# A change to a kernel

A Trainium2 kernel in raw Bass. Each change is traced through the code before it is run; then its result is given, and at the end why.

## The inputs

From the reference program:

~~~python
D_MODEL = 1024
BATCH = 1
SEQ = 512
DEPTH = 2
D_ATTN = 512
ATTN_HEADS = 4
ATTN_QK_DIM = 64
ATTN_V_DIM = 128
Q_BLOCK = 128
REL_BUCKETS = 32
REL_MAX_DISTANCE = 128
SUBLN_EPS = 1e-5
D_HYENA = 512
HYENA_ORDER = 2
HYENA_SHORT_CONV = 3
N_DIRS = 2
FILTER_BANDS = 16
FILTER_EMB = 2 * FILTER_BANDS + 1
FILTER_WIDTH = 64
FAST_DECAY_PCT = 0.3
SLOW_DECAY_PCT = 1.5
DECAY_TARGET = 1e-2
NORM_EPS = 1e-6
FILTER_CH = N_DIRS * HYENA_ORDER * D_HYENA
W_IN_COLS = 4 * D_ATTN + 4 * D_HYENA + 2 * D_MODEL
GDN_HEADS = 4
GDN_DK = 128
GDN_DV = 128
GDN_CHUNK = 64
CONV_K = 4
MLA_HEADS = 8
MLA_Q_LORA = 384
MLA_KV_LORA = 256
MLA_NOPE = 128
MLA_ROPE = 64
MLA_DV = 128
ROPE_THETA = 10000.0
LRU_WIDTH = 512
LRU_BLOCKS = 8
LRU_BW = LRU_WIDTH // LRU_BLOCKS
RG_C = 8.0
RMS_EPS = 1e-6
L2_EPS = 1e-6
GDN_WIDTH = GDN_HEADS * GDN_DV
MLA_WIDTH = MLA_HEADS * MLA_DV
MIX_WIDTH = GDN_WIDTH + MLA_WIDTH + LRU_WIDTH
MLA_QK = MLA_NOPE + MLA_ROPE
IN_WIDTH = sum(IN_SPLITS)
def setup_inputs(seed=0):
    out = dict(first_inputs(seed))
    for name, value in second_inputs(seed + 1).items():
        if name != "x":
            out[name + "_2"] = value
    return out
def setup_inputs(seed=0):
    import zlib
    import numpy as np
    out = dict(_drawn_inputs(seed))
    spreads = {}
    factors = {'conv_b': 6.359,
     'flt_b1': 3.507,
     'flt_b2': 2.712,
     'flt_freq': 8.0,
     'norm_gain_2': 8.0,
     'gdn_out_norm_2': 8.0,
     'mla_q_norm_2': 8.0,
     'mla_kv_norm_2': 8.0,
     'lru_conv_b_2': 4.9,
     'lru_b_r_2': 27.911,
     'lru_b_i_2': 8.0,
     'final_norm_2': 26.775}
    for name, (base, spread) in spreads.items():
        noise = np.random.default_rng([zlib.crc32(name.encode()), seed]).standard_normal(out[name].shape)
        drawn = base * np.exp(spread * noise) if base else spread * noise
        out[name] = __import__('jax').numpy.asarray(drawn.astype(out[name].dtype))
    for name, factor in factors.items():
        out[name] = (out[name] * factor).astype(out[name].dtype)
    return out
~~~

## The kernel

This version passes the check below. Parts that the changes do not touch are left out, as marked.

~~~python
import math
from contextlib import ExitStack
import numpy as np
import concourse.bass as bass
from concourse import mybir
ALU = mybir.AluOpType
ACT = mybir.ActivationFunctionType
AX = mybir.AxisListType
F32 = mybir.dt.float32
F32R = mybir.dt.float32r
P = 128
S = 512
D = 1024
KT = D // P
NT = S // P
DEPTH = 2
# ... lines 17 to 45 left out
SPLIT = ("u", "q", "k", "v", "za", "zh", "gh", "ga", "lx", "gc", "gba", "lz", "mq", "mkv", "gz", "mz",
         "wo", "wo2")
PARTS = {"A0": 0, "M0": 1, "A1": 2, "M1": 3, "B0": 4, "V0": 5, "B1": 6, "V1": 7}
LATE_PARTS = {"M0": 0, "M1": 1, "V0": 2, "V1": 3}
def columns(parts):
    at, n = {}, 0
    for name, k in parts:
        at[name] = n
        n += k
    return at, n
# ... lines 56 to 61 left out
FILTERS_AFTER = {5: (0, (0, 1)), 6: (0, (2, 3)), 9: (1, (0, 1)), 10: (1, (2, 3))}
SPECTRUM_AFTER = 8
BESIDE_HYENA = {
    (0, "ut"): [("q", 0)], (0, "us"): [("q", j) for j in range(1, 4)] + [("k", j) for j in range(4)] + [("v", 0)],
    (0, "iy"): [("v", 1)], (1, "ut"): [],
    (1, "us"): [("v", 2), ("v", 3)] + [("za", j) for j in range(4)] + [("zh", 0), ("zh", 1)],
}
BESIDE_ATTENTION = [[("gh", n)] if n < KT else [("ph", n - KT)] for n in range(H * NT)]
BESIDE_LATENT = [[] for _ in range(MH * NT)]
for _h in range(1, MH):
    BESIDE_LATENT[NT * _h] = [("mz", _h - 1)]
for _h, _n in enumerate((10, 18, 22, 26)):
    BESIDE_LATENT[_n] = [("gz", _h)]
BESIDE_STATE = [[("kn", n)] if n < 4 else [("vv", n - 4)] for n in range(NC_)]
TURN_AT = {1: "vN", 2: "kN"}
BEFORE_HEAD_NORM = [(1,), (2,), (3, 4), (5,), (6, 7)]
def psum_plan():
    jobs = [("ss", "A0")] + [("bias", h, half) for h in range(H) for half in range(2)]
    def transform(kind, l, o):
        return [(kind, l, o, n) for n in range(8)]
    for l in range(DEPTH):
        jobs += [("ss", f"A{l}")] if l else []
        for j in range(12):
            jobs += [("mlp", l, j // 2)] if j in (0, 2, 4) else []
            jobs += [("u", l, j)]
            turn, tbs = FILTERS_AFTER.get(j, (0, ()))
            jobs += [("flt", l, turn, tb, d) for tb in tbs for d in range(DIRS)]
            jobs += transform("fs", l, 0) if j == SPECTRUM_AFTER else []
        for o in range(ORDERS):
            jobs += [("ut", l, o, tb) for tb in range(4)] + [(g, l, j) for g, j in BESIDE_HYENA[o, "ut"]]
            jobs += transform("fs", l, 1) if o == 0 else []
            jobs += transform("us", l, o) + [(g, l, j) for g, j in BESIDE_HYENA[o, "us"]]
            jobs += [("iy", l, o, ct) for ct in range(4)]
            jobs += [(g, l, j) for g, j in BESIDE_HYENA[o, "iy"]] if o == 0 else []
        jobs += [("vt", l, j) for j in range(4)] + [("zh", l, j) for j in range(2, 4)]
        todo = [(h, i) for h in range(H) for i in range(NT)]
        for n, (h, i) in enumerate(todo):
            if n == 0:
                jobs += [("s", l, h, i, 0), ("s", l, h, i, 1)]
            if n + 1 < len(todo):
                jobs += [("s", l, *todo[n + 1], 0), ("s", l, *todo[n + 1], 1)]
            jobs += [(g, l, j) for g, j in BESIDE_ATTENTION[n]]
            jobs += [("wt", l, h, i)] + ([("o", l, h - 1)] if i == 0 and h else [])
        jobs += [("ga", l, 0), ("o", l, H - 1)]
        for h in range(H):
            jobs += [("ga", l, j) for j in BEFORE_HEAD_NORM[h]] + [("os", l, h)]
        jobs += [("ga", l, j) for j in BEFORE_HEAD_NORM[H]]
        jobs += [(g, l, j) for g in ("pa", "wo") for j in range(KT)] + [("ps", l)]
    for l in range(DEPTH):
        jobs += [("ss", f"B{l}")] + [("lx", l, j) for j in range(4)] + [("gc", l, j) for j in range(4)]
        jobs += [("lg", l, j, gate) for j in range(4) for gate in range(2)]
        jobs += [("gc", l, j) for j in range(4, 8)] + [("gba", l)] + [("gc", l, j) for j in range(8, 12)]
        jobs += [("lz", l, j) for j in range(4)] + [("l2", l, 0), ("mq", l, 0), ("l2", l, 1), ("mq", l, 1), ("mq", l, 2)]
        jobs += [("lb", l, j) for j in range(8)] + [("gN", l)]
        jobs += [("gB", l, h, 1) for h in range(H)] + [("mkv", l, 0)]
        jobs += [("gB", l, h, 0) for h in range(H)] + [("mkv", l, 1), ("mkv", l, 2)]
        jobs += [(g, l, tt) for g in ("kk", "qk") for tt in range(NT)]
        jobs += [("qs", l), ("ks", l)] + [("X0", l, tt) for tt in range(NT)]
        for n in range(1, len(LEVELS)):
            jobs += [("P", l, n, tt) for tt in range(NT)] + ([("qr", l, n - 3)] if n >= 3 else [])
            jobs += [(TURN_AT[n], l, tt) for tt in range(NT)] if n in TURN_AT else []
            jobs += [(g, l, n, tt) for tt in range(NT) for g in (("dXT", "dX") if n < len(LEVELS) - 1 else ("dXT",))]
        jobs += [("qr", l, 3)] + [(g, l, tt) for tt in range(NT) for g in ("w", "u_")]
        for ck in range(NC_):
            jobs += [("vn", l, ck), ("qn", l, ck), ("oc", l, ck)] + ([("su", l, ck)] if ck < NC_ - 1 else [])
            jobs += [(g, l, j) for g, j in BESIDE_STATE[ck]]
        jobs += [("kn", l, h) for h in range(4, MH)] + [("on", l)]
        jobs += [("vv", l, h) for h in range(4, MH)] + [("nb", l, h) for h in range(H)]
        todo = [(h, i) for h in range(MH) for i in range(NT)]
        for n, (h, i) in enumerate(todo):
            jobs += ([("ms", l, h, i), ("ms", l, *todo[1])] if n == 0 else [])
            jobs += ([("ms", l, *todo[n + 2])] if n + 2 < len(todo) else [])
            jobs += [(g, l, j) for g, j in BESIDE_LATENT[n]]
            jobs += [("mt", l, h, i)] + ([("mo", l, h - 1)] if i == 0 and h else [])
        jobs += [("mo", l, MH - 1)]
        jobs += [("mz", l, MH - 1)] + [("wo2", l, j) for j in range(KT)]
    return jobs + [("ss", "F")]
def weight_chunks():
    split, direct = [], []
    per = {"pa": 2, "ph": 2, "qr": 2, "qn": 2, "kn": 2, "vv": 2}
# ... lines 142 to 148 stand in the diff
            direct.append((job, (g, l, n + per[g] - 1)))
    return split, direct
# ... lines 151 to 157 stand in the diff
        todo.append((-5 if n < 2 else at[direct[n - 2][1]] + 0.2, "direct", n))
    for l in range(DEPTH):
        todo += [(at["flt", l, 0, 3, 1] + 0.3, "filter weights", l), (at["u", l, 9] + 0.3, "park", l),
                 (at["iy", l, 0, 3] + 0.3, "unpark", l),
                 (at["iy", l, 1, 3] + 0.3, "bias", l), (at["os", l, H - 1] + 0.3, "x in", f"A{l}"),
                 (at["ps", l] + 0.3, "x out", f"A{l}"), (at["mo", l, MH - 1] + 0.4, "x in", f"B{l}")]
        if l:
            todo += [(at["os", l - 1, H - 1] + 0.4, "layer", l), (at["wo2", l - 1, KT - 1] + 0.3, "x out", f"B{l - 1}")]
    todo += [(at["ps", DEPTH - 1] + 0.2, "gate blocks", 0), (at["mo", 0, MH - 1] + 0.3, "gate blocks", 1)]
    return [what for _, *what in sorted(todo)]
NORMS = {"A0": 0, "A1": 1, "B0": 2, "B1": 3, "F": 4}
LV = len(LEVELS)
STEPS = {
    "post_acc": (DEPTH,), "sq_acc": (DEPTH,), "ones": (), "sel": (), "gc_rows": (DEPTH,), "beta_rows": (DEPTH,), "relb": (H,), "sq": (5, KT), "h": (5, KT), "h_hi": (8, KT), "h_lo": (4, KT // 2), "h_lo_odd": (4, KT // 2), "h_rest": (4, KT),
    "post": (DEPTH, KT), "x": (DEPTH, KT // 2), "x_odd": (DEPTH, KT // 2),
    "lam_sums": (DEPTH, 2), "lam_exp": (DEPTH,), "uc_mid": (DEPTH, 12),
    "lmax": (DEPTH, H, NT, 2), "exp": (DEPTH, H, NT, 2), "w": (DEPTH, H, NT), "o_sq": (DEPTH, H), "ya": (DEPTH, H),
    "mlp_arg": (DEPTH, 3), "mlp_sb": (DEPTH, 3), "decay": (DEPTH, ORDERS, 4), "pq1": (DEPTH, ORDERS, 4),
    "hg": (DEPTH, ORDERS), "yeo": (DEPTH, ORDERS, 4), "z_out": (DEPTH, ORDERS, 4), "zh_used": (DEPTH, 4),
    "ga_sig": (DEPTH, 2), "gh_sig": (DEPTH, 2), "gated": (DEPTH, KT), "post_sq": (DEPTH, KT),
    "lx_mid": (DEPTH, 4), "lru_y": (DEPTH,), "loga": (DEPTH, 4), "la": (DEPTH, 4), "lt": (DEPTH, 4), "lv": (DEPTH, 4),
    "lsq": (DEPTH, 4), "lh": (DEPTH, 4), "ga_dt": (DEPTH,), "ga_y": (DEPTH,), "lz_used": (DEPTH, 4),
    "l2_inv": (DEPTH, 2), "on_inv": (DEPTH,), "z_silu": (DEPTH, 3), "kr_rot": (DEPTH,), "kr": (DEPTH,), "gc_mid": (DEPTH, 12),
    "gc_sb": (DEPTH, 12), "decays": (DEPTH,), "l2_sq": (DEPTH, 8), "exp_gc": (DEPTH,),
    "exp_rest": (DEPTH,), "beta_decay": (DEPTH,), "egb": (DEPTH, H), "dexp": (DEPTH, NT), "qg": (DEPTH, H),
    "XT0": (DEPTH, NT), "Mt": (DEPTH, NT), "Mt_next": (DEPTH, LV - 2, NT), "state0": (DEPTH,), "on_sq": (DEPTH, H),
    "cq_sq": (DEPTH, 5), "cq_norm": (DEPTH, 3), "ckv_norm": (DEPTH, 2), "qr_rot": (DEPTH, 4), "qr_sb": (DEPTH, 4),
    "oc_hi": (DEPTH, 4), "oc_rest": (DEPTH, 4), "oa_hi": (DEPTH, 4), "oa_rest": (DEPTH, 4), "wo2_half": (DEPTH, KT),
    "kr_hi": (DEPTH,), "kr_lo": (DEPTH,), "qr_hi": (DEPTH, MH), "qr_lo": (DEPTH, MH), "mmax": (DEPTH, MH, NT), "mp": (DEPTH, MH, NT), "mixed": (DEPTH, 12),
}
def program(nc, t):
    ctx = ExitStack()
    with ctx:
        def sb(name, shape):
            return ctx.enter_context(nc.sbuf_tensor(name, shape, F32))
        def sem(name):
            return ctx.enter_context(nc.semaphore(name))
        h_hi = sb("h_hi", [P, KT, S])
        h_lo = sb("h_lo", [P, KT, S])
        wraw = sb("wraw", [P, 2, CHUNK])
        w_hi = sb("w_hi", [P, 2, CHUNK])
        w_lo = sb("w_lo", [P, 2, CHUNK])
        wdir = sb("wdir", [P, 2, CHUNK])
        con = sb("con", [P, NCON])
        colA = sb("colA", [P, DEPTH, NCOL_A])
        colB = sb("colB", [P, DEPTH, NCOL_B])
        ones = sb("ones", [P, P])
        onecol = sb("onecol", [P, 2 * H])
        rs = sb("rs", [P, S])
        tmp = sb("tmp", [P, 2, S])
        small = sb("small", [P, 64])
        lamv = sb("lamv", [P, 4, 64])
        mlpw = sb("mlpw", [FW, 2 * FW + DIRS * FW])
        mlpc = sb("mlpc", [DIRS * FW, 4])
        heads4 = sb("heads4", [H, DEPTH, 2])
        sel = sb("sel", [PAIR, H * P])
        relb = sb("relb", [BUCKETS, H])
        banks = [ctx.enter_context(nc.psum_tensor(f"bank{i}", [P, 512], F32)) for i in range(8)]
        ARENA = 31360
        with nc.sbuf_tensor("arena", [P, ARENA], F32) as arena:
            pass
        def region(plan):
            at, n = {}, 0
            for name, size in plan:
                at[name] = n
                n += size
            assert n <= ARENA, n
            return at
        def view(at, name, *shape):
            n = int(np.prod(shape))
            a = arena[:, at[name]:at[name] + n]
            if len(shape) == 1:
                return a
            ax = "abcd"[:len(shape)]
            return a.rearrange(f"p ({' '.join(ax)}) -> p {' '.join(ax)}", **dict(zip(ax, shape)))
        HYENA = 16640
        ra = region([("dft", 1280), ("idft", 1024), ("uc", 6144), ("q", 2048), ("k", 2048), ("v", 2048), ("za", 2048)])
        rh = region([("_", HYENA), ("pq", 4096), ("HG", 4096), ("uN", 2048), ("UV", 2048), ("ot", 1024),
                     ("fwo", 512), ("aT", 512)])
        rt = region([("_", HYENA), ("bias", H * SPAN), ("o", 2048), ("L", 2048), ("WT", 4096),
# ... lines 238 to 259 left out
        def typed(name, at, n):
            if at > typed_to[0]:
                sb(f"under_{name}", [P, at - typed_to[0]])
            typed_to[0] = at + n
            return sb(name, [P, n])
        typed_to = [0]
        def tiles8(at):
            return arena[:, at:at + KT * S].rearrange("p (k s) -> p k s", k=KT)
        rb = region([("oa", 2048), ("oc", 2048), ("mq", 1536), ("mkv", 1024), ("kr", 512), ("v", 2048), ("lt", 2048),
                     ("kbe", 2048), ("XT", 2048), ("X", 2048), ("q", 2048), ("k", 2048), ("qg", 2048), ("at", 2048),
# ... lines 270 to 276 left out
        dtm, ltm = view(rb, "at", 4, H, P), view(rb, "lt", 4, H, P)
# ... lines 278 to 295 left out
        hs.update({"A1": hs["A0"], "B0": hs["A0"], "F": hs["B1"]})
        lu, lr, li, la, lbb = (view(rb, n, 4, S) for n in ("lt", "XT", "X", "qg", "at"))
# ... lines 298 to 335 left out
        split, direct = weight_chunks()
        SPLIT_AT = {job: n for n, job in enumerate(split)}
# ... lines 338 to 341 left out
        def count(name, *index):
            n = 0
            for i, size in zip(index, STEPS[name], strict=True):
                n = n * size + NORMS.get(i, i)
# ... lines 346 to 350 left out
        def after(name, *index):
            return steps[name], count(name, *index)
# ... lines 353 to 364 left out
        def _(sp):
# ... lines 366 to 371 left out
            for kind, n in load_order():
                if kind == "split":
                    if n >= 2:
                        sp.wait_ge(lo_done, n - 1)
                    f = KT * width(split[n])
# ... lines 377 to 429 left out
                elif kind == "x out":
# ... lines 431 to 434 left out
                    else:
                        sp.wait_ge(*read("wo2", l, KT - 1))
# ... lines 437 to 443 left out
        def _(pe):
# ... lines 445 to 457 left out
            def split_tile(*job, parts=None, ps=None):
                n = SPLIT_AT[job]
                wd = width(job)
                hi, lo = (part[:, n % 2, 0:KT * wd].rearrange("p (k n) -> p k n", k=KT) for part in (w_hi, w_lo))
                begun = ps is not None
                if not begun:
                    ps = take(*job)
                pe.wait_ge(hi_done, n + 1)
                for k in range(KT):
                    if parts:
                        pe.wait_ge(*after("h_hi", PARTS[parts], k))
                    mm(ps[0:wd, 0:S], hi[:, k, :].bitcast(F32R), h_hi[:, k, :].bitcast(F32R), start=k == 0 and not begun,
                       stop=False)
                if parts:
                    pe.wait_ge(lo_done, n + 1)
                    for k in range(KT):
                        mm(ps[0:wd, 0:S], lo[:, k, :].bitcast(F32R), h_hi[:, k, :].bitcast(F32R), start=False, stop=False)
                for k in range(KT):
                    if parts:
                        pe.wait_ge(*after("h_lo_odd" if k % 2 else "h_lo", LATE_PARTS[parts], k // 2))
                    ins = mm(ps[0:wd, 0:S], hi[:, k, :].bitcast(F32R), h_lo[:, k, :].bitcast(F32R), start=False,
                             stop=bool(parts) and k == KT - 1)
                if not parts:
                    pe.wait_ge(lo_done, n + 1)
                    for k in range(KT):
                        ins = mm(ps[0:wd, 0:S], lo[:, k, :].bitcast(F32R), h_hi[:, k, :].bitcast(F32R), start=False,
                                 stop=k == KT - 1)
                ins.then_inc(filled(*job), 1)
            def split_pair(first, second, parts):
                n = SPLIT_AT[first]
# ... lines 488 to 491 left out
                for k in range(KT):
                    pe.wait_ge(*after("h_hi", PARTS[parts], k))
# ... lines 494 to 496 left out
                for ps, hi, lo, job in pair_:
                    for k in range(KT):
                        pe.wait_ge(*after("h_rest", parts, k))
# ... lines 500 to 518 left out
            for l in range(DEPTH):
# ... lines 520 to 538 left out
                def tile(g, j):
                    if g in SPLIT:
                        split_tile(g, l, j)
# ... lines 542 to 563 left out
                for j in range(12):
# ... lines 565 to 568 left out
                    elif j > 1:
                        split_tile("u", l, j)
                    if j == 5:
                        pe.wait_ge(*after("mlp_sb", l, 2))
                    turn, tbs = FILTERS_AFTER.get(j, (0, ()))
# ... lines 574 to 660 left out
                for j in range(KT):
                    split_tile("wo", l, j, parts=None if j else f"M{l}")
                column_sums(("ps", l), [(hs["A0"][:, 0, :], ("post_acc", l))])
            for l in range(DEPTH):
# ... lines 665 to 667 left out
                def tile(g, j=None):
                    if g in SPLIT:
                        split_tile(*((g, l) if j is None else (g, l, j)))
# ... lines 671 to 695 left out
                for j in range(2, 4):
                    split_tile("lx", l, j)
# ... lines 698 to 810 left out
                pe.wait_ge(*after("qg", l, H - 1))
                pe.wait_ge(*after("ckv_norm", l, 1))
                pe.wait_ge(*read("qk", l, NT - 1))
                for ck in range(NC_):
                    tt, off = ck // 2, CH * (ck % 2)
                    part = slice(off, off + CH)
                    pe.wait_ge(*(read("su", l, ck - 1) if ck else after("state0", l)))
                    ps = take("vn", l, ck)
                    for h in range(H):
                        ins = mm(ps[part, h * P:(h + 1) * P], wT[:, tt, h, part], st[:, ck % 2, h, :],
                                 start=True, stop=True)
                    ins.then_inc(filled("vn", l, ck), 1)
                    tile("qn", ck)
                    out = take("oc", l, ck)
                    for h in range(H):
                        mm(out[:, h * CH:(h + 1) * CH], st[:, ck % 2, h, :], qg[:, h, ck * CH:(ck + 1) * CH],
                           start=h == 0, stop=False)
                    pe.wait_ge(*read("vn", l, ck))
                    if ck < NC_ - 1:
                        ps = take("su", l, ck)
                        for h in range(H):
                            ins = mm(ps[:, h * P:(h + 1) * P], kg[part, tt, h, :], vnew[part, tt % 2, h, :],
                                     start=True, stop=True)
                        ins.then_inc(filled("su", l, ck), 1)
                    for h in range(H):
                        ins = mm(out[:, h * CH:(h + 1) * CH], vnew[part, tt % 2, h, :], dtm[part, tt, h, part],
                                 start=False, stop=h == H - 1)
                    ins.then_inc(filled("oc", l, ck), 1)
                    for g, j in BESIDE_STATE[ck]:
                        if g == "vv":
                            values_tile(j)
                        else:
                            tile(g, j)
                for h in range(4, MH):
                    tile("kn", h)
                row_sums(("on", l), [onsq[:, h, :] for h in range(H)], [("on_sq", l, h) for h in range(H)])
                for h in range(4, MH):
                    values_tile(h)
                for h in range(H):
                    ps = take("nb", l, h)
                    if h == 0:
                        pe.wait_ge(*after("on_inv", l))
                    broadcast(ps, h, 0).then_inc(filled("nb", l, h), 1)
                def mscores(h, i):
                    n = (i + 1) * P
                    ps = take("ms", l, h, i)
                    mm(ps[:, 0:n], qn[:, h, i * P:(i + 1) * P], kn[:, h, 0:n], start=True, stop=False)
                    if i == 0:
                        pe.wait_ge(*after("kr_lo", l))
                        pe.wait_ge(*after("qr_lo", l, h))
                    turned = qr_parts[:, h, i * P:(i + 1) * P].bitcast(F32R)
                    mm(ps[:, 0:n], turned, kr_parts[:, 0, 0:n].bitcast(F32R), start=False, stop=False)
                    mm(ps[:, 0:n], turned, kr_parts[:, 1 + h % 2, 0:n].bitcast(F32R),
                       start=False, stop=True).then_inc(filled("ms", l, h, i), 1)
                def mturn(h, i):
                    ps = take("mt", l, h, i)
                    pe.wait_ge(*after("mp", l, h, i))
                    for kb in range(i + 1):
                        ins = nc.tensor.transpose(ps[:, kb * P:(kb + 1) * P], pm[:, (NT * h + i) % 3, kb * P:(kb + 1) * P], ident)
                    ins.then_inc(filled("mt", l, h, i), 1)
                def mvalues(h):
                    ps = take("mo", l, h)
                    pe.wait_ge(*read("mt", l, h, NT - 1))
                    for kb in range(NT):
                        ins = mm(ps[:, kb * P:S], vn[:, h, kb * P:(kb + 1) * P], PT[:, h % 2, kb, kb * P:S],
                                 start=kb == 0, stop=kb == NT - 1)
                    ins.then_inc(filled("mo", l, h), 1)
                todo = [(h, i) for h in range(MH) for i in range(NT)]
                pe.wait_ge(*read("vv", l, MH - 1))
                mscores(*todo[0])
                mscores(*todo[1])
                for n, (h, i) in enumerate(todo):
                    if n + 2 < len(todo):
                        mscores(*todo[n + 2])
                    for g, j in BESIDE_LATENT[n]:
                        tile(g, j)
                    mturn(h, i)
                    if i == 0 and h:
                        mvalues(h - 1)
                mvalues(MH - 1)
# ... lines 891 to 897 stand in the diff
                    pe.wait_ge(hi_done, n + 1)
                    for k, (part, rest, part_made, rest_made) in enumerate(own):
                        if j == 0:
                            pe.wait_ge(*after(*part_made))
                        mm(ps[:, 0:S], hi[:, k, :].bitcast(F32R), part.bitcast(F32R), start=k == 0, stop=False)
                    pe.wait_ge(lo_done, n + 1)
                    for k, (part, rest, part_made, rest_made) in enumerate(own):
                        mm(ps[:, 0:S], lo[:, k, :].bitcast(F32R), part.bitcast(F32R), start=False, stop=False)
                    for k, (part, rest, part_made, rest_made) in enumerate(own):
                        if j == 0:
# ... lines 908 to 914 stand in the diff
            a = nc.scalar.activation
            steps_done = [0]
            def link(ins):
                steps_done[0] += 1
                ins.then_inc(act_step, 1)
                act.wait_ge(act_step, steps_done[0])
            act.dma_start(onehot, t["onehot"]).then_inc(bias_in, 16)
            act.dma_start(relb[:, :], t["rel_bias"]).then_inc(bias_in, 16)
            def split_weights(n):
# ... lines 924 to 940 stand in the diff
                link(a(small[:, 60:61], small[:, 4:5], ACT.Sqrt))
            def squares(ph, x_done):
                if ph in ("B1", "F"):
                    load_roots()
                for k in range(KT):
                    if ph in ("B1", "F"):
                        await_split("wo2", NORMS[ph] - 3, k)
                    act.wait_ge(*x_done(k))
                    a(hs[ph][:, k, :], xs[ph][:, k, :], ACT.Square).then_inc(up("sq", ph, k), 1)
                    act.wait_ge(*after("sq", ph, k))
            def root(job, n, eps, dst=rs[:, :]):
                act.wait_ge(*full(*job))
                a(dst, bank(*job)[:, 0:S], ACT.Sqrt, scale=1.0 / n, bias=eps).then_inc(release(*job), 1)
                act.wait_ge(*read(*job))
            act.wait_ge(*after("ones"))
            load_roots()
            squares("A0", lambda k: (x_first[k // 4], 16))
            root(("ss", "A0"), D, EPS6)
            split_weights(0)
            for h in range(H):
                for half in range(2):
                    act.wait_ge(*full("bias", h, half))
                    a(wide[:, h, half * 512:half * 512 + 512], bank("bias", h, half)[:, :], ACT.Copy).then_inc(release("bias", h, half), 1)
            split_weights(1)
            act.wait_ge(const_in, 16 * NCONST)
            a(sel[:, :].bitcast(F32R), sel_raw, ACT.Copy).then_inc(up("sel"), 1)
            for l in range(DEPTH):
                ph = f"A{l}"
                ca = lambda name, n=0: colA[:, l, COL_A[name] + n:COL_A[name] + n + 1]
                if l:
                    squares(ph, lambda k: after("x_odd" if k % 2 else "x", l - 1, k // 2))
                    root(("ss", ph), D, EPS6)
                parts_hi(ph, hs[ph], lambda k: after("h", ph, k))
                def keep(g, j):
                    dst = {"q": qA, "k": kA, "v": vA, "gh": PH, "ga": PA}[g]
                    await_split(g, l, j)
                    a(dst[:, j, :], bank(g, l, j)[:, 0:S], ACT.Copy, scale=0.125 if g == "q" else 1.0).then_inc(release(g, l, j), 1)
                    act.wait_ge(*read(g, l, j))
                def conv_mid(j):
                    await_split("u", l, j)
                    a(uc[:, j, :], bank("u", l, j)[:, 0:S], ACT.Identity, scale=ca("cw", 12 + j),
                      bias=ca("cb", j)).then_inc(up("uc_mid", l, j), 1)
                act.wait_ge(*after("mlp_arg", l, 0))
                a(aT[0:FW, :], aT[0:FW, :], ACT.Sin).then_inc(up("mlp_sb", l, 0), 1)
                def decays(turn, tbs):
                    if tbs[0] == 0:
                        act.wait_ge(delta_in, 64 * l + 32 * (turn + 1))
                        link(a(delta, delta, ACT.Abs))
                    for tb in tbs:
                        if tb >= 2:
                            act.wait_ge(*after("pq1", l, turn, tb - 2))
                        elif turn:
                            act.wait_ge(*after("hg", l, 0))
                        a(fls[tb % 2][:, 0:2, :], delta, ACT.Exp,
                          scale=con[:, CON["t"] + tb:CON["t"] + tb + 1]).then_inc(up("decay", l, turn, tb), 1)
                def filter_twos(turn):
                    if turn:
                        act.wait_ge(*after("hg", l, 0))
                    for part in range(2):
                        act.wait_ge(*full("fs", l, turn, 2 * part + 1))
                        a(tmp[:, part, :], bank("fs", l, turn, 2 * part + 1)[:, :], ACT.Copy).then_inc(release("fs", l, turn, 2 * part + 1), 1)
                        act.wait_ge(*read("fs", l, turn, 2 * part + 1))
                for j in range(12):
                    if j in (2, 4):
                        act.wait_ge(*after("mlp_arg", l, j // 2))
                        span_ = FW * (DIRS if j == 4 else 1)
                        a(aT[0:span_, :], aT[0:span_, :], ACT.Sin).then_inc(up("mlp_sb", l, j // 2), 1)
                    if j == 5:
                        decays(0, (0, 1))
                    conv_mid(j)
                    if j == 6:
                        decays(0, (2, 3))
                    if j == SPECTRUM_AFTER:
                        filter_twos(0)
                    if j == 9:
                        decays(1, (0, 1))
                    if j == 10:
                        decays(1, (2, 3))
                act.wait_ge(*after("lam_sums", l, 1))
                a(small[:, 12:14], small[:, 10:12], ACT.Exp).then_inc(up("lam_exp", l), 1)
# ... lines 1021 to 1133 left out
            for l in range(DEPTH):
                ph = f"B{l}"
                cb = lambda name, n=0: colB[:, l, COL_B[name] + n:COL_B[name] + n + 1]
                squares(ph, lambda k: read("wo2", l - 1, k) if l else
# ... lines 1138 to 1341 left out
                parts_hi(f"V{l}", ob, lambda k: after("mixed", l, 4 + k))
            squares("F", lambda k: read("wo2", DEPTH - 1, k))
            root(("ss", "F"), D, EPS6)
        @block.vector
        def _(dve):
# ... lines 1347 to 1390 left out
            for l in range(DEPTH):
# ... lines 1392 to 1456 left out
                for j in range(12):
# ... lines 1458 to 1462 left out
                    turn, tbs = FILTERS_AFTER.get(j, (0, ()))
# ... lines 1464 to 1558 left out
                        v.tensor_tensor(PH[:, j, :], bank("ph", l, j)[:, 0:S], PH[:, j, :], ALU.mult).then_inc(release("ph", l, j), 1)
# ... lines 1560 to 1596 left out
            for l in range(DEPTH):
# ... lines 1598 to 1881 left out
                lo_odd(f"V{l}", ob)
                dve.wait_ge(x_in, 16 * (DEPTH + l + 1))
                for k in range(KT):
                    dve.wait_ge(*full("wo2", l, k))
                    v.tensor_tensor(xs["F"][:, k, :], xs["F"][:, k, :], bank("wo2", l, k)[:, 0:S], ALU.add).then_inc(release("wo2", l, k), 1)
                    dve.wait_ge(*read("wo2", l, k))
# ... lines 1888 to 1892 left out
        def _(pool):
            starts = {}
            for l in range(DEPTH):
                for ph, src, job in ((f"M{l}", PA, ("wo", l, 0)), (f"V{l}", ob, ("wo2a", l, 0))):
                    starts[SPLIT_AT[job] + 2] = ph, src
# ... lines 1898 to 1908 left out
            for n in range(len(split)):
                for l in range(DEPTH):
                    if n == SPLIT_AT["mz", l, 0] + 2:
                        next_blocks(l)
                    if n == SPLIT_AT[(("u", 1, 0), ("lx", 0, 0))[l]] + 2:
# ... lines 1914 to 1920 left out
                f = KT * width(split[n])
# ... lines 1922 to 1971 left out
def kernel(**inputs):
# ... lines 1973 to 1978 left out
    def table(*parts):
        return np.stack([np.concatenate([cols(f(l)) for f in parts], 1) for l in range(DEPTH)], 1)
    w2 = x["w_in_2"]
    widths = (512, 512, 512, 4, 4, 512, QL, KVL, ROPE, 1024, 512, 512)
    cut = dict(zip(("gq", "gk", "gv", "gb", "ga", "gz", "mq", "mkv", "mkr", "mz", "lx", "lz"),
                   np.split(w2, np.cumsum(widths)[:-1], axis=-1)))
# ... lines 1985 to 1988 left out
    first = dict(zip(("q", "k", "v", "za", "u", "zh", "ga", "gh"),
                     np.split(x["w_in"], np.cumsum((512, 512, 512, 512, 1536, 512, 1024))[:].tolist(), axis=-1)))
# ... lines 1991 to 1994 left out
    whole.update(pa=x["w_pa"], ph=x["w_ph"], wo=x["w_out"], qn=uq[..., :P].reshape(DEPTH, QL, -1),
                 qr=uq[..., P:].reshape(DEPTH, QL, -1), kn=ukv[..., :P].reshape(DEPTH, KVL, -1),
                 vv=ukv[..., P:].reshape(DEPTH, KVL, -1))
    whole["wo2"] = np.concatenate([x["w_out_2"][:, 1536:], x["w_out_2"][:, :1536]], 1)
# ... lines 1999 to 2002 left out
    split, direct = weight_chunks()
    halves = {"wo2a": slice(0, D), "wo2": slice(D, 2 * D)}
    w_split = np.stack([chunk("wo2" if job[0] == "wo2a" else job[0], job[1], job[2] if len(job) > 2 else 0,
                              rows=halves.get(job[0], slice(None))) for job in split])
# ... lines 2007 to 2047 left out
~~~

## The check

Each version is built for the chip and then run in the instruction-level simulator with its race detector on. The run must end, and the outputs must be finite and agree with the reference within bounds. A version can fail by a data race, a semaphore race, a deadlock, NaN or inf, wrong values, a read of memory that it has not written, or a refusal by the build. The simulator fills memory that was never written with NaN and refuses most reads of bytes that still belong to an earlier tile.

## Change 1, to the kernel above

~~~diff
--- before.py
+++ after.py
@@ -142,7 +142,7 @@
     for job in psum_plan():
         g, l, n = job[0], job[1], job[-1]
         if g == "wo2":
-            split.append(("wo2a", l, n))
+            split += [("wo2a", l, m) for m in {0: (0, 1), 1: ()}.get(n, (n,))]
         if g in SPLIT:
             split.append(job)
         if g in per and n % per[g] == 0:
@@ -151,7 +151,7 @@
 def load_order():
     at = {job: n for n, job in enumerate(psum_plan())}
     split, direct = weight_chunks()
-    at.update({("wo2a", l, j): at["wo2", l, j] - 0.05 for l in range(DEPTH) for j in range(KT)})
+    at.update({("wo2a", l, j): at["wo2", l, 0 if j == 1 else j] - (0.03 if j == 1 else 0.05) for l in range(DEPTH) for j in range(KT)})
     todo = [(-9, "layer", 0), (-7, "transforms", 0), (-6, "bias rows", 0)]
     todo += [(at[split[n - 4]] + 0.1 if n >= 4 else -10 if n < 2 else -8, "split", n) for n in range(len(split))]
     for n in range(len(direct)):
@@ -891,7 +891,7 @@
                 tile("mz", MH - 1)
                 own = [(oc_hi[:, j, :], oc_rest[:, j, :], ("oc_hi", l, j), ("oc_rest", l, j)) for j in range(4)] + \
                       [(oa_hi[:, j, :], oa_rest[:, j, :], ("oa_hi", l, j), ("oa_rest", l, j)) for j in range(4)]
-                for j in range(KT):
+                def own_half(j):
                     ps = take("wo2", l, j)
                     n = SPLIT_AT["wo2a", l, j]
                     hi, lo = (part[:, n % 2, :].rearrange("p (k n) -> p k n", k=KT) for part in (w_hi, w_lo))
@@ -908,7 +908,12 @@
                             pe.wait_ge(*after(*rest_made))
                         ins = mm(ps[:, 0:S], hi[:, k, :].bitcast(F32R), rest.bitcast(F32R), start=False, stop=False)
                     ins.then_inc(up("wo2_half", l, j), 1)
-                    split_tile("wo2", l, j, parts=None if j else f"V{l}", ps=ps)
+                    return ps
+                begun = own_half(0), own_half(1)
+                split_tile("wo2", l, 0, parts=f"V{l}", ps=begun[0])
+                split_tile("wo2", l, 1, ps=begun[1])
+                for j in range(2, KT):
+                    split_tile("wo2", l, j, ps=own_half(j))
             column_sums(("ss", "F"), [(hs["F"][:, 0, :], ("sq_acc", 1))])
         @block.scalar
         def _(act):
@@ -924,17 +929,22 @@
                 act.wait_ge(raw_in[n % 2], 16 * (n // 2 + 1))
                 f = KT * width(split[n])
                 a(w_hi[:, n % 2, 0:f].bitcast(F32R), wraw[:, n % 2, 0:f], ACT.Copy).then_inc(hi_done, 1)
+            def follow_half(l, j):
+                act.wait_ge(*after("wo2_half", l, j))
+                if SPLIT_AT["wo2a", l, j] + 2 < len(split):
+                    split_weights(SPLIT_AT["wo2a", l, j] + 2)
             def await_split(*job):
                 if job[0] == "wo2":
-                    n = SPLIT_AT[("wo2a", *job[1:])] + 2
-                    act.wait_ge(*after("wo2_half", *job[1:]))
-                    if n < len(split):
-                        split_weights(n)
+                    l, j = job[1:]
+                    for m in {0: (1,), 1: ()}.get(j, (j,)):
+                        follow_half(l, m)
                 act.wait_ge(*full(*job))
                 if SPLIT_AT[job] + 2 < len(split):
                     split_weights(SPLIT_AT[job] + 2)
             def parts_hi(ph, src, wait):
                 for k in range(KT):
+                    if ph[0] == "V" and k == 4:
+                        follow_half(int(ph[1]), 0)
                     act.wait_ge(*wait(k))
                     a(h_hi[:, k, :].bitcast(F32R), src[:, k, :], ACT.Copy).then_inc(up("h_hi", PARTS[ph], k), 1)
             def load_roots():
~~~

### Trace

**Step 1. The diff in order.**
- `weight_chunks`: the split list around `wo2` changes from a0, w0, a1, w1, a2, w2... to a0, a1, w0, w1, a2, w2... (aj is `wo2a` j, wj is `wo2` j). It sets `SPLIT_AT`, the n % 2 slots of `wraw`, `w_hi` and `w_lo`, and the packing of `w_split`.
- `load_order`: the key of a1 moves to `at["wo2", l, 0] - 0.03`.
- PE: the loop body becomes `own_half(j)`; halves 0 and 1 run before tiles 0 and 1, so two PSUM groups are open at once.
- ACT: `follow_half` is split out of `await_split`; half 0 is followed inside `parts_hi` at k == 4 of V; half 1 is followed in `await_split("wo2", l, 0)`.

**Step 2. The list and the packed weights.** Let N = `SPLIT_AT["wo2a", l, 0]`. `{0: (0, 1), 1: ()}.get(n, (n,))` gives a0 = N, a1 = N+1, w0 = N+2, w1 = N+3, a2 = N+4, w2 = N+5, up to a7 = N+14, w7 = N+15. Each job appears once. The host stacks `w_split` by `for job in split`, taking rows from `halves` and the column tile from `job[2]`, so the data moves with the list. By `psum_plan`, N-1 is mz 7 and N-2 is mz 6.

**Step 3. Are the load keys in order?** Let X = `at["wo2", l, 0]`. The keys run a0 X-0.05, a1 X-0.03, w0 X, w1 X+1, a2 X+1.95, w2 X+2. They increase along the list, so `at[split[n - 4]] + 0.1` keeps the loads in n order, which the alternating `raw_in[n % 2]` counts need. The load of N+2 keys on mz 6 and that of N+3 on mz 7 (X-0.9), as positions N+2 and N+3 did before. The "x in" of B keys on mo 7, X-2+0.4, so it still lies between them. The load of N+2 waits `lo_done, n - 1` = N+1, meaning that Pool has finished a0; that needs nothing from the new PE order.

**Step 4. Does ACT split every chunk once, in order?** `hi_done` is a plain count, so order matters.
- `await_split` mz 6 splits N (a0); mz 7 splits N+1, now a1. Their calls stand in left-out lines; `parts_hi(f"V{l}"...)` ends the layer's printed ACT code, and no later printed call names mz.
- `parts_hi` at k = 4 calls `follow_half(l, 0)`: waits `wo2_half` 0, splits N+2 (w0).
- `await_split` wo2 0: `{0: (1,)...}` waits `wo2_half` 1 and splits N+3 (w1); waits full w0; splits N+4 (a2).
- wo2 1: no half; waits full w1; splits N+5 (w2).
- wo2 2: waits `wo2_half` 2, splits N+6 (a3); waits full w2, splits N+7 (w3).
- wo2 7: half 7 splits N+16, full w7 splits N+17; for l = 1 both are cut by `< len(split)`.

The sequence N through N+17 has no gap or repeat.

**Step 5. Is a weight slot overwritten while PE reads it?** N+2 takes slot 0, last used by a0; the split waits `wo2_half` 0, attached to the last matmul of that half. The Trainium skill's page on PSUM says an engine-attached update fires on completion, and the TensorE page says matmuls complete in program order, so all a0 reads of `w_hi` and `w_lo` are over. N+3 takes slot 1 after `wo2_half` 1. N+4 follows full w0, N+5 follows full w1, N+6 follows `wo2_half` 2. Every overwrite waits for the chunk two places earlier. Pool's wait before it writes `w_lo` is left out; its input `w_hi` of chunk n sits behind the same waits.

**Step 6. Can the new wait in the middle of `parts_hi` close a cycle?** ACT has issued h_hi V 0..3 and waits for `wo2_half` (l, 0). PE reaches it through `mvalues(MH - 1)`, mz 7, `take("wo2", l, 0)`, hi_done N+1, lo_done N+1, and the oc/oa hi and rest parts. The split of a0 comes with mz 6. The own parts are not `ob`, the source of V; the gz tiles that precede them lie at latent places 10, 18, 22 and 26. None of the printed PE waits of half 0 names h_hi V or chunk N+2. The producers of the oc/oa parts are left out, so their place is not read here. The cycle is not found.

**Step 7. Pool's turn at N+2.** `starts[SPLIT_AT[job] + 2]` uses `wo2a` 0, so V's remainder work is tied to chunk N+2, formerly a1 and now w0, which the first V tile itself uses. Could Pool then wait on that tile? Pool's remainder work needs h_hi V; ACT releases half 0, issues the split of N+2, then h_hi 4..7, all without w0. PE in w0 waits hi_done N+3, h_hi 0..7, then `lo_done, n + 1` = N+3, then `h_lo`. Whichever way Pool orders remainders and w_lo of N+2, both inputs come from ACT, before any PE result of w0. DVE's `lo_odd` likewise feeds on h_hi. The chain is slower but acyclic.

**Step 8. Half 1 and tile 1.** `own_half(1)` needs hi_done N+2 and lo_done N+2: a1 is split at mz 7 and Pool's iteration N+1 precedes the V start. It skips the waits on parts because `if j == 0` ran on the same PE queue in half 0. Tile w0 passes `parts=f"V{l}"`, so V's h_hi and h_lo waits precede tile 1, which has `parts=None` and needs hi_done N+4 and lo_done N+4. ACT supplies N+3 from wo2_half 1, which PE has passed before w0, so PE does not wait on its own later work.

**Step 9. Two open groups.** `take` is called for wo2 0 then wo2 1, matching the job order in `psum_plan`. The skill's PSUM page warns that a second `first_mm` clears another open group's bits in the same bank and quadrant. The jobs are consecutive and each holds a full 512-column bank; two live jobs need different banks among eight. `start=k == 0 and not begun` keeps w0 and w1 adding to their own halves. The `take` lines are left out, but wo2 1 needs only an older occupant released. DVE reads only after `full("wo2", l, k)`, which comes from `filled` at the end of each tile, in order 0, 1.

**Step 10. Overwriting h_hi and names.** The h_hi writes of V at k < 4 do not move earlier; k ≥ 4 only moves later. The halves read oc/oa, not h_hi. `wo2_half` still increments 0..7 on PE, its `after` counts match. `int(ph[1])` is valid for V0 and V1; M parts skip the branch. `own_half(j)` evaluates before `split_tile` for j ≥ 2, giving the old order.

**Step 11. Forecast.** No fault is found. The riskiest new access is ACT's write of w0 into slot 0 inside `parts_hi`; `act.wait_ge(*after("wo2_half", l, j))` closes it, and the PE side of that wait needs nothing later from ACT in the printed lines. The remaining doubt is an unseen producer of the own parts. A pass is forecast.

Verdict before the run: it passes the check (chance of passing: 87 in 100).

### Result

The version passed the check. It also gave the right result on a Trainium2 chip.

## Why change 1 passed

A near version deadlocked:

~~~text
DeadlockException: Deadlock detected!
simulate(): machine quiescent with 54 timeline(s) still parked — deadlock:
  core 0 I-12874: parked on SemWait { wait: SyncWait { sync_type: semaphore, id: 203, ant_name: Some("raw_in1"), wait_mode: sem_ge_imm, wait_value: Some(1248), wait_reg: None }, receive_overhead_ns: 8 }
  core 0 I-17038: parked on SemWait { wait: SyncWait { sync_type: semaphore, id: 107, ant_name: Some("sq"), wait_mode: sem_ge_imm, wait_value: Some(25), wait_reg: None }, receive_overhead_ns: 11 }
[cut]
~~~

From that version to this one:

~~~diff
--- before.py
+++ after.py
@@ -152,5 +152,5 @@
     at = {job: n for n, job in enumerate(psum_plan())}
     split, direct = weight_chunks()
-    at.update({("wo2a", l, j): at["wo2", l, max(j, 2) if j != 1 else 0] - (0.03 if j == 1 else 0.05) for l in range(DEPTH) for j in range(KT)})
+    at.update({("wo2a", l, j): at["wo2", l, 0 if j == 1 else j] - (0.03 if j == 1 else 0.05) for l in range(DEPTH) for j in range(KT)})
     todo = [(-9, "layer", 0), (-7, "transforms", 0), (-6, "bias rows", 0)]
     todo += [(at[split[n - 4]] + 0.1 if n >= 4 else -10 if n < 2 else -8, "split", n) for n in range(len(split))]
~~~

The easiest break was the order in which SP issues the weight loads. `load_order` sorts them by the key of `split[n - 4]`, while `sp.wait_ge(lo_done, n - 1)` needs chunk n-2 finished first. So no load may stand ahead of the load of chunk n-2, and keys that rise along the split list ensure that.

Counting `SPLIT` jobs puts layer 0's a0 at 112 + 39 = 151, giving a1 152, w0 153, w1 154, a2 155. With X = `at["wo2", 0, 0]`, this version keys a0 X-0.05, a1 X-0.03, w0 X. Loads 155, 156 and 157 sort at X+0.05, X+0.07 and X+0.1, in order.

The near version's `max(j, 2)` moved a0 to X+1.95. Load 155 sorted at X+2.05, behind 156 (X+0.07) and 157 (X+0.1). Load 157 waits `lo_done` 156, which needs chunk 155 processed, yet its load stands later on the same queue. ACT waits `16 * (n // 2 + 1)`; n = 155 gives 1248 on slot 1, exactly the parked `raw_in1` wait. The `sq` 25 wait is the first square of B1, likely downstream. On ACT, `follow_half` keeps the matching split order.

The trace in hindsight. The forecast was right. Step 3 decided it: it listed the keys, saw that they rise along the list and tied that to load order, though it named the `raw_in` counts and did not follow what `lo_done` does when order breaks.

Step 5 is false for layer 0: "N+2 takes slot 0" and "N+3 takes slot 1". There N = 151, so 153 uses slot 1 and 154 slot 0; the text fits layer 1, where N = 206. Step 11 repeats "slot 0". The protection by equal parity is unaffected.

Steps 4 to 7 and 9 lean on left-out lines: the mz calls, the producers of the own parts, Pool's waits and `take`. The pass settles those doubts for the simulator, and the chip run gave the right result.

To carry over. When a change reorders a list of prefetched chunks whose loads are sorted by separate keys, compute the keys for the moved entries and check that they rise in list order, since an in-order load queue stops at a load that waits for the consumption of a chunk whose own load stands behind it. Here load 156 could pass 155, because it needs only chunk 154, and load 157 could not.
